# A change to a kernel

A Trainium2 kernel in raw Bass. Each change is traced through the code before it is run; then its result is given, and at the end why.

## The inputs

From the reference program:

~~~python
D_MODEL = 1024
BATCH = 1
SEQ = 256
DEPTH = 2
N_EVEN = (DEPTH + 1) // 2
N_ODD = DEPTH // 2
DN_ALPHA = (2.0 * DEPTH) ** 0.25
DN_BETA = (8.0 * DEPTH) ** -0.25
LN_EPS = 1e-5
NEG = -1e30
Q_BLOCK = 128
GM_WIDTH = D_MODEL // 2
GM_GROUPS = 4
GM_GROUP_DIM = GM_WIDTH // GM_GROUPS
GM_CHUNK = 128
MLA_HEADS = 8
MLA_NOPE = 64
MLA_ROPE = 32
MLA_V = 64
MLA_Q_RANK = D_MODEL // 4
MLA_KV_RANK = D_MODEL // 8
ROPE_BASE = 10000.0
AB_IN = 2 * GM_WIDTH + MLA_Q_RANK + MLA_KV_RANK + MLA_ROPE
AB_MIX = GM_WIDTH + MLA_HEADS * MLA_V
AB_SPLITS = (GM_WIDTH, 2 * GM_WIDTH, 2 * GM_WIDTH + MLA_Q_RANK,
             2 * GM_WIDTH + MLA_Q_RANK + MLA_KV_RANK)
NSA_HEADS = 16
NSA_GROUPS = 2
NSA_HPG = NSA_HEADS // NSA_GROUPS
NSA_DH = 64
NSA_CMP_LEN = 32
NSA_CMP_STRIDE = 16
NSA_CMP_HIDDEN = 256
NSA_SEL_LEN = 64
NSA_TOPK = 8
NSA_SEL_QBLOCK = 64
NSA_WINDOW = 512
NSA_BRANCHES = 3
NSA_KV = NSA_GROUPS * NSA_DH
C_MIX = NSA_HEADS * NSA_DH
NSA_FORCE = 1e4
MOE_GROUPS = 4
def setup_inputs(seed=0):
    out = dict(first_inputs(seed))
    for name, value in second_inputs(seed + 1).items():
        if name != "x":
            out[name + "_2"] = value
    return out
def setup_inputs(seed=0):
    import zlib
    import numpy as np
    out = dict(_drawn_inputs(seed))
    spreads = {}
    factors = {'ab_gm_ln_b': 7.038,
     'ab_mla_q_norm': 5.566,
     'ab_mla_kv_norm': 3.625,
     'c_cmp_pos': 3.972,
     'c_gate_b': 5.108,
     'moe_b_rg': 5.027,
     'moe_b_re': 5.488,
     'norm_mix_2': 7.652,
     'norm_ffn_2': 3.483,
     'attn_q_norm_2': 8.0,
     'attn_k_norm_2': 8.0,
     'moe_b_rg_2': 7.678,
     'moe_b_re_2': 6.547,
     'final_norm_2': 2.834}
    for name, (base, spread) in spreads.items():
        noise = np.random.default_rng([zlib.crc32(name.encode()), seed]).standard_normal(out[name].shape)
        drawn = base * np.exp(spread * noise) if base else spread * noise
        out[name] = __import__('jax').numpy.asarray(drawn.astype(out[name].dtype))
    for name, factor in factors.items():
        out[name] = (out[name] * factor).astype(out[name].dtype)
    return out
~~~

## The kernel

This version passes the check below. Parts that the changes do not touch are left out, as marked.

~~~python
from contextlib import ExitStack
import numpy as np
import concourse.bass as bass
from concourse import mybir
F32 = mybir.dt.float32
I32 = mybir.dt.int32
ALU = mybir.AluOpType
ACT = mybir.ActivationFunctionType
AX = mybir.AxisListType
P = 128
D = 1024
TOK = 256
TT = TOK // P
KC = D // P
# ... lines 15 to 35 left out
class Phase:
    def __init__(self, kind, layer, fn=0):
        self.kind, self.layer, self.fn = kind, layer, fn
        self.slot0 = 0
# ... lines 40 to 44 left out
    def slots(self):
        if self.kind == "moe":
            return ROUNDS * moe_slots(self.fn)
        return {"ab": 6, "nsa": 20, "mod": 0, "gqa": 18, "fourier": 2}[self.kind]
# ... lines 49 to 63 left out
ROWS_BY = {"gqa": 16, "fourier": 26}
def rows_before(moe, g):
    return sum(len(ns) for m in MOD_ROWS for h, ns in MOD_ROWS[m].items() if (m, h) < (moe, g))
class Place:
    def __init__(self, slot, use, after):
        self.slot, self.use, self.after = slot, use, after
def ring_places(plan):
    places = []
    last = {}
    uses = [0] * DEEP
    for ph in plan:
        if ph.kind == "moe":
            own = sorted(range(RING), key=lambda i: last.get(i, -1))
# ... lines 77 to 80 left out
        else:
            order = sorted(range(RING), key=lambda i: last.get(i, -1))
        rest = [i for i in order if i not in RETIRED.get(ph.moe, ())] if ph.kind == "moe" else order
        for n in range(ph.slots()):
            i = order[n] if n < len(order) else rest[(n - len(order)) % len(rest)]
            uses[i] += 1
            places.append(Place(i, uses[i], last.get(i)))
# ... lines 88 to 91 left out
def build_model(nc, a, out, plan):
    at = ring_places(plan)
    with ExitStack() as ctx:
# ... lines 95 to 100 left out
        XT = sb("XT", [P, KC, TOK])
# ... lines 102 to 107 left out
        early_rows = sb("early", [P, D])
# ... lines 109 to 118 left out
        before = sb("before", [P, P])
# ... lines 120 to 128 left out
        acc = ctx.enter_context(nc.psum_tensor("acc", [P, TT, D], F32))
# ... lines 130 to 134 left out
        full = [sem(f"slot{i}_full") for i in range(DEEP)]
# ... lines 136 to 156 left out
        S = {}
# ... lines 158 to 168 left out
        def slot(q):
            i = at[q].slot
            return ring[:, i, :] if i < RING else lent[i - RING]
        def slot_wait(eng, q):
            eng.wait_ge(full[at[q].slot], FILL * at[q].use)
# ... lines 174 to 176 left out
        def slot_fill(sp, q, parts):
            slot_free(sp, q)
            for dst, src in parts:
                sp.dma_start(dst, src).then_inc(full[at[q].slot], 16)
# ... lines 181 to 196 left out
        def source(ph):
            return X if ph.kind in ("ab", "nsa") or (ph.kind == "moe" and ph.fn == FN1) else HM
# ... lines 199 to 202 left out
        def input_wait(eng, ph, t=TT - 1):
# ... lines 204 to 217 left out
        def transpose_tensor(pe, src, ph):
            for t in range(TT):
                if ph.kind == "nsa":
# ... lines 221 to 276 left out
        def ln_vector(dve, ph, link, mixed=False):
# ... lines 278 to 366 left out
        m_xg = XT[:, :, 0:P]
# ... lines 368 to 373 left out
        m_yg = XT[:, :, P:TOK]
# ... lines 375 to 409 left out
        def router_tensor(pe, ph):
            src = source(ph)
            for t in range(TT):
# ... lines 413 to 421 left out
                for k in range(KC):
                    last = nc.tensor.matmul(pa[:, t, 0:NG + NE], XT[:, k, t * P:(t + 1) * P], wr[:, k, :], start=(k == 0), stop=(k == KC - 1))
# ... lines 424 to 503 left out
        def whole_sync(sp, ph, g):
            names = moe_names(ph)
            for i in range(moe_slots(ph.fn)):
                q = ph.slot0 + g * moe_slots(ph.fn) + i
                if at[q].after is None and at[q].slot >= RING:
                    lent_wait(sp, ph, at[q].slot)
                slot_free(sp, q)
                if across(ph.fn, g, i):
                    w, half, u = across(ph.fn, g, i)
                    src = names[w][g * SIDE:(g + 1) * SIDE].rearrange("j (h p u r) f -> h u p j (r f)", h=ph.fn // FN1, p=P, u=2)[half, u]
                    sp.dma_start(slot(q).rearrange("p (j f) -> p j f", j=SIDE), src).then_inc(full[at[q].slot], FILL)
# ... lines 515 to 517 left out
                sp.dma_start(slot(q).rearrange("p (j f) -> p j f", j=2), src).then_inc(full[at[q].slot], FILL)
        def lent_wait(sp, ph, i):
# ... lines 520 to 522 left out
            else:
                sp.wait_ge(s_out, mixer.out0 + mixer.nout)
                if mixer.kind == "nsa":
                    for n in (MODC - 2, MODC - 1):
                        sp.wait_ge(rows_moved[n % 2], rows_count(0, n))
        def round_sync(sp, ph, g, wait_free, fills, slot_of, inc):
            gate, up, down = moe_names(ph)
# ... lines 530 to 533 left out
            for i in range(n):
                dst = slot_of(i)
                wait_free(i)
                if i < n - n_down:
                    for m, w in enumerate((gate, up)):
# ... lines 539 to 547 left out
        def across_up_tensor(fn, rows, s0, bank, wait_full, free, slot_of, n, at_half=None):
# ... lines 549 to 626 left out
        def round_tensor(pe, ph, r, t, wait_full, free, slot_of, whole=False, g=None):
# ... lines 628 to 746 left out
        def moe_sync(sp, ph):
# ... lines 748 to 754 left out
            with sp.If(more > 0):
                sp.wait_ge(freed, ph.slot0 + PASS_AT * n)
# ... lines 757 to 766 left out
        def moe_tensor(pe, ph):
            n = moe_slots(ph.fn)
            router_tensor(pe, ph)
            def main_round(g):
                q = ph.slot0 + g * n
                round_tensor(pe, ph, R[0], g + ROUNDS * ph.moe, lambda i: slot_wait(pe, q + i), (freed, 1),
                             lambda i: slot(q + i), whole=True, g=g)
# ... lines 774 to 789 left out
        def moe_other(eng, ph, body):
            n = moe_slots(ph.fn)
            up = n - ph.fn // P
            def main_round(g):
                body(R[0], g + ROUNDS * ph.moe, g,
                     lambda e: e.wait_ge(freed, ph.slot0 + g * n + up - 2),
                     lambda e: e.wait_ge(freed, ph.slot0 + g * n + up),
                     lambda e: e.wait_ge(freed, ph.slot0 + g * n + n))
# ... lines 798 to 840 left out
        MODC = 6 * D // 512
# ... lines 842 to 848 left out
        part_copied, row_ps, row_copied = sem("part_copied"), sem("row_ps"), sem("row_copied")
        bias_loaded = sem("bias_loaded")
        rows_moved = [sem(f"rows_moved{i}") for i in range(2)]
        def rows_count(layer, n):
            done = 0
            for l in range(layer + 1):
                for m in range(n % 2, MODC if l < layer else n + 1, 2):
                    done += 32 if l == 0 and m < CTXC else 16
            return done
        def d_part(n, early):
            if early is None:
                return early_rows[:, n % 2 * 512:(n % 2 + 1) * 512]
            return work[:, 5120 + n % 2 * 512:5632 + n % 2 * 512] if n >= early else XT[:, 2 * (n % 2):2 * (n % 2) + 2, :].rearrange("p k c -> p (k c)")
        def w_mod_sync(sp, ph, layer):
            w = a["w_mod_2"][layer]
            for n in range(MODC):
                q = ph.slot_mod + n
                dst = slot(q).rearrange("p (k c) -> p k c", k=KC)
# ... lines 867 to 873 left out
        def between(block, ph, layer, early):
            def step(eng, i):
                n = early + i // 2
                if i % 2 and n < MODC:
                    block(eng, ph, layer, n, early)
            return step
        def block_tensor(pe, ph, layer, n, early):
            if n == 0:
                pe.wait_ge(cond_silu, layer + 1)
            else:
                pe.wait_ge(part_copied, MODC * layer + n)
            q = ph.slot_mod + n
            slot_wait(pe, q)
            w = slot(q).rearrange("p (k c) -> p k c", k=KC)
# ... lines 888 to 892 left out
        def block_scalar(act, ph, layer, n, early):
            act.wait_ge(freed, ph.slot_mod + n + 1)
            if n >= 2:
                act.wait_ge(rows_moved[n % 2], rows_count(layer, n - 2))
            nc.scalar.copy(d_part(n, early), d_bank).then_inc(part_copied, 1)
        def rows_pool(pool, layer, early):
            if layer:
                pool.wait_ge(row_ps, MODC + CTXC)
            pool.dma_start(mod_rows[64:64 + MODC, :], a["b_mod_2"][layer].rearrange("(n c) -> n c", c=512)).then_inc(bias_loaded, 16)
            for n in range(MODC):
                pool.wait_ge(part_copied, MODC * layer + n + 1)
                part = d_part(n, early)
# ... lines 905 to 907 left out
        flat_xt = XT[:, 0:4, :].rearrange("p k c -> p (k c)")
        def rows_tensor(pe, ph, g):
            blocks = MOD_ROWS.get(ph.moe, {}).get(g, ())
            if blocks:
                layer = int(ph.moe > 1)
                pe.wait_ge(bias_loaded, 16 * (layer + 1))
                for n in (MODC - 2, MODC - 1):
# ... lines 915 to 917 left out
        def rows_done(pe, ph, g):
            if g in MOD_ROWS.get(ph.moe, {}):
                pe.wait_ge(row_copied, rows_before(ph.moe, g) + 2)
        def rows_scalar(act, ph, g):
            blocks = MOD_ROWS.get(ph.moe, {}).get(g, ())
            if (ph.moe, g) == (1, 2):
                act.wait_ge(freed, ph.slot0 + 7)
            if (ph.moe, g) == (1, 6):
                act.wait_ge(cx_ready, 1)
            if (ph.moe, g) == (2, 1):
                act.wait_ge(freed, ph.slot0 + DEEP)
            for i, n in enumerate(blocks):
                act.wait_ge(row_ps, rows_before(ph.moe, g) + i + 1)
                dst = mod[:, n * 512:(n + 1) * 512] if n < MODC else c_mod[:, (n - MODC) * 512:(n - MODC + 1) * 512]
# ... lines 932 to 978 left out
        def stream_sync(sp, w, q0, n, kk, width):
            for i in range(n):
                dst = slot(q0 + i)[:, 0:kk * width].rearrange("p (k c) -> p k c", k=kk)
                src = weights_of(w, slice(0, width), kk, i)
                h = kk // 2
                slot_fill(sp, q0 + i, [(dst[:, 0:h, :], src[:, 0:h, :]), (dst[:, h:kk, :], src[:, h:kk, :])])
# ... lines 985 to 991 left out
        s_gated, s_out = sem("gated_inverse"), sem("heads_copied")
        def s_banks(i):
            return (pa, pb)[i % 2]
        CAUSAL = dict(e=t_e, more_blocks=None, width=lambda i: 6 * P, rows=[(0, 0, P), (P, 2, TOK)], blocks=[(0, 0), (P, P), (2 * P, 512), (3 * P, 512 + P), (512, TOK), (512 + P, 512 + TOK)])
        WHOLE = dict(e=t_e, more_blocks=None, width=lambda i: 8 * P, rows=[(0, 0, 512)], blocks=[(b * P, b * P) for b in range(8)])
        def pair_rows(v, lo, w):
            return v.rearrange("p (u c) -> p u c", u=2)[:, :, lo:lo + w]
        def att_tensor(pe, ph, sp):
            n0, n = ph.att0, ph.natt
            for i in range(n + 3):
                if i < n:
                    if i >= 2:
                        pe.wait_ge(s_exp, n0 + i - 1)
                    for dst, lhs, rhs, *first in sp["scores"](i, s_banks(i)):
                        last = nc.tensor.matmul(dst, lhs, rhs, start=first != [False], stop=True, skip_group_check=bool(first))
                    last.then_inc(s_done, 1)
                j = i - 2
                if 0 <= j < n:
                    pe.wait_ge(s_norm, n0 + j + 1)
                    if j >= 1:
                        pe.wait_ge(s_ptc, n0 + j)
                    for dst, src in sp["blocks"]:
                        last = nc.tensor.transpose(acc[:, 1, dst:dst + P], sp["e"][:, j % 2, src:src + P], ident[:, :])
                    if sp["more_blocks"]:
                        last = sp["more_blocks"](pe, j, last)
                    last.then_inc(s_pt, 1)
                j = i - 3
                if j >= 0:
                    pe.wait_ge(s_ptc, n0 + j + 1)
                    done = j // sp["per_pair"]
                    if j % sp["per_pair"] == 0 and done:
                        pe.wait_ge(s_out, ph.out0 + ph.nout - n // sp["per_pair"] + done)
                    for dst, lhs, rhs, first, end in sp["values"](j, sp["pt"][:, j % 2, :]):
                        last = nc.tensor.matmul(dst, lhs, rhs, start=first, stop=end, skip_group_check=True)
                    last.then_inc(s_pv, 1)
                if sp["extra"]:
                    sp["extra"](pe, i)
        def att_scalar(act, ph, sp):
            n0, n = ph.att0, ph.natt
            for i in range(n + 3):
# ... lines 1032 to 1050 left out
                if j >= 0 and j % sp["per_pair"] == sp["per_pair"] - 1:
                    act.wait_ge(s_pv, n0 + j + 1)
                    to, heads = sp["out"](j // sp["per_pair"])
                    nc.scalar.copy(to, heads).then_inc(s_out, 1)
                if sp["extra"]:
                    sp["extra"](act, i)
        def att_vector(dve, ph, sp):
            n0, n = ph.att0, ph.natt
            v = nc.vector
            for i in range(n + 1):
                if i < n:
                    dve.wait_ge(s_done, n0 + i + 1)
                    flat = s_banks(i)[:, :, :].rearrange("p a c -> p (a c)")
                    if sp["masked"]:
# ... lines 1065 to 1068 left out
                        dve.wait_ge(s_masked, ph.masked0 + i + 1)
                    if i >= 2:
                        dve.wait_ge(s_exp, n0 + i - 1)
                    for lo, k, width in sp["rows"]:
                        last = v.tensor_reduce(t_m[:, i % 2, k:k + 2], pair_rows(flat, lo, width), AX.X, ALU.max, negate=True)
                    last.then_inc(s_max, 1)
                j = i - 1
                if j >= 0:
                    dve.wait_ge(s_exp, n0 + j + 1)
                    sums = t_s[:, j % 2, 0:2 * len(sp["rows"])]
                    v.reciprocal(sums, sums).then_inc(s_sumr, 1)
                    dve.wait_ge(s_sumr, n0 + j + 1)
                    if sp["gate"]:
                        sums = sums.rearrange("p (t u) -> p t u", u=2)
                        v.tensor_tensor(sums, sums, sp["gate"](j), ALU.mult).then_inc(s_gated, 1)
                        dve.wait_ge(s_gated, j + 1)
                    for lo, k, width in sp["rows"]:
                        x = pair_rows(sp["e"][:, j % 2, :], lo, width)
                        last = v.tensor_tensor(x, x, bc(t_s[:, j % 2, k:k + 2].unsqueeze(2), [P, 2, width]), ALU.mult)
# ... lines 1088 to 1103 stand in the diff
            for h in range(2):
                for c in range(KC):
                    last = nc.tensor.matmul(acc[:, 1, h * 512:(h + 1) * 512], XT[:, c, P:TOK], row(c)[:, h * 512:(h + 1) * 512],
                                            start=(c == 0), stop=(c == KC - 1))
                    if c == 3 and h == 1:
                        last.then_inc(freed, 1)
                if h == 0:
                    last.then_inc(mix_half, 1)
            last.then_inc(freed, 1)
            pe.wait_ge(freed, q0 + 2)
            pe.sem_inc(mix_done, 1)
        NH, HD, NKV = 16, 64, 4
        NKEY = 2 * TOK
        area = Area(work)
        g_k = area.take(4, NKV, 2, HD)
        g_v = area.take(4, NKV * HD)
        g_hct = area.take(KC, TOK)
        g_q = g_hct
        g_tmp = area.take(D)
        g_cx = area.take(TT, D)
        area.at = 8480
        g_root = area.take(48)
# ... lines 1126 to 1136 left out
        def gqa_spec(extra=None, extra_vector=None):
            def scores(i, banks):
# ... lines 1139 to 1142 left out
            def values(i, weights):
# ... lines 1144 to 1148 left out
            def out(n):
                t, pair = 2 * n // PAIRS, 2 * n % PAIRS
                return XT[:, pair:pair + 2, t * P:(t + 1) * P], acc[:, 0, 0:TOK].rearrange("p (n c) -> p n c", c=P)
            return dict(WHOLE, scores=scores, values=values, masked=False, gate=None, per_pair=2, extra=extra, extra_vector=extra_vector,
                        out=out, pt=work[:, 0:2048].rearrange("p (a c) -> p a c", a=2))
        BLOCK_AT = {i: n for n, i in enumerate([1, 2, 3, 4, *range(7, MODC + 3)])}
# ... lines 1155 to 1157 left out
        def gqa_sync(sp, ph):
            stream_sync(sp, a["attn_w_qkv_2"][0], ph.slot0, 4, 2, D + 2 * NKV * HD)
            w_mod_sync(sp, ph, 1)
            stream_sync(sp, a["attn_w_o_2"][0], ph.slot_mod + MODC, 2, 4, D)
# ... lines 1162 to 1169 left out
        def gqa_tensor(pe, ph):
            def w_of(k):
                return slot(ph.slot0 + k // 2)[:, 0:3072].rearrange("p (k c) -> p k c", k=2)[:, k % 2, :]
            pe.wait_ge(R[0]["y_copied"], 2 * ROUNDS * 2 + START)
            for k in range(KC):
                if k % 2 == 0:
                    slot_wait(pe, ph.slot0 + k // 2)
# ... lines 1177 to 1183 left out
            for k in range(KC):
                for t in range(TT):
                    last = nc.tensor.matmul(acc[:, 0, t * 512:(t + 1) * 512], XT[:, k, t * P:(t + 1) * P], w_of(k)[:, D:D + 512],
                                            start=(k == 0), stop=(k == KC - 1))
            last.then_inc(kv_done, 1)
            for k in range(KC):
                for h in range(2):
                    last = nc.tensor.matmul(acc[:, 1, h * 512:(h + 1) * 512], XT[:, k, 0:P], w_of(k)[:, h * 512:(h + 1) * 512],
# ... lines 1192 to 1199 left out
            for k in range(KC):
                for h in range(2):
                    last = nc.tensor.matmul(acc[:, 0, h * 512:(h + 1) * 512], XT[:, k, P:TOK], w_of(k)[:, h * 512:(h + 1) * 512],
# ... lines 1203 to 1205 left out
            pe.wait_ge(q_ready, 1)
            for c in range(KC):
                last = nc.tensor.transpose(acc[:, 1, c * P:(c + 1) * P], HM[:, 0, c * P:(c + 1) * P], ident[:, :])
            last.then_inc(qt_ps, 1)
            pe.wait_ge(kt_copied, 2)
            pe.wait_ge(qt_copied, 2)
            pe.wait_ge(q_copied, TT)
            def extra(pe, i):
                if i in BLOCK_AT:
                    if i == 7:
                        pe.wait_ge(qt_copied, 4)
                    block_tensor(pe, ph, 1, BLOCK_AT[i], None)
                if i in TURN_AT:
                    h = TURN_AT[i]
                    if h == 0:
                        pe.wait_ge(part_copied, MODC + 4)
                        pe.wait_ge(q_ready, 2)
                    else:
                        pe.wait_ge(qt_copied, 3)
# ... lines 1225 to 1232 stand in the diff
                act.wait_ge(h_ready, TT * moe.lnh + t + 1)
                square_scalar(act, X[:, t, :], 32 + t, spare_bank, tile_squares)
            act.wait_ge(kv_done, 1)
            for t in range(TT):
                nc.scalar.copy(g_k[:, 2 + t, :, 0, :], pa[:, t, 0:256].rearrange("p (j e) -> p j e", j=NKV)).then_inc(cx_kv, 1)
                nc.scalar.copy(g_v[:, 2 + t, :], pa[:, t, 256:512]).then_inc(cx_kv, 1)
            transpose_scalar(act, ph.xt, XT)
            cond_scalar(act, ph, 1)
            act.wait_ge(q_done, 1)
            nc.scalar.activation(g_sq[0], acc[:, 1, :], ACT.Square).then_inc(q_squared, 1)
            nc.scalar.copy(HM[:, 0, :], acc[:, 1, :]).then_inc(q_copied, 1)
            act.wait_ge(kt_ps, 1)
            nc.scalar.copy(g_kt[:, 0:2, :], pa[:, :, :]).then_inc(kt_copied, 1)
            nc.scalar.copy(g_kt[:, 2:4, :], pb[:, :, :]).then_inc(kt_copied, 1)
            act.wait_ge(freed, ph.slot0 + 4)
            nc.scalar.activation(g_sq[1], acc[:, 0, :], ACT.Square).then_inc(q_squared, 1)
            nc.scalar.copy(HM[:, 1, :], acc[:, 0, :]).then_inc(q_copied, 1)
            act.wait_ge(qt_ps, 1)
            nc.scalar.mul(g_q[:, 0:4, 0:P], acc[:, 1, 0:512].rearrange("p (k c) -> p k c", c=P), HD ** -0.5).then_inc(qt_copied, 1)
            def extra(act, i):
                if i in BLOCK_AT:
                    block_scalar(act, ph, 1, BLOCK_AT[i], None)
                if i in TURN_AT:
                    turned, to = second_heads(TURN_AT[i])
                    act.wait_ge(qt_ps, 2 + TURN_AT[i])
                    nc.scalar.mul(to, turned, HD ** -0.5).then_inc(qt_copied, 1)
            att_scalar(act, ph, gqa_spec(extra))
        def gqa_vector(dve, ph, link):
# ... lines 1261 to 1264 left out
            transpose_vector(dve, ph.xt, XT)
# ... lines 1266 to 1321 left out
            def extra(dve, i):
                if i == 0:
                    rstd_wait(dve)
                    dve.wait_ge(q_copied, TT)
                    link(scale(1))
                elif i <= 3:
                    rotate(heads(1), 1, 0, (i - 1,))
                    if i == 3:
                        dve.sem_inc(q_ready, 1)
            att_vector(dve, ph, gqa_spec(extra_vector=extra))
# ... lines 1332 to 1347 left out
        def fourier_sync(sp, ph):
            stream_sync(sp, a["fourier_w_o_2"][0], ph.slot0, 2, 4, D)
        def ahead_pool(pool, ph):
            if plan[ph.i + 1].layer == 0:
                pool.wait_ge(freed, ph.slot0 + 6)
                pool.dma_start(g_cx, a["ctx_2"][0].rearrange("(t p) d -> p t d", p=P)).then_inc(cx_loaded, 16)
            else:
                pool.wait_ge(cx_ready, 1)
                for n in (MODC - 2, MODC - 1):
# ... lines 1357 to 1369 left out
            next_router_pool(pool, ph)
            tile_pows(pool, RMS_EPS)
        def fourier_tensor(pe, ph):
            pe.wait_ge(f_loaded, 32)
            for t in range(TT):
                pe.wait_ge(h_half, TT * (ph.h - 1) + t + 1)
                for c in range(KC):
                    if c == KC // 2:
                        input_wait(pe, ph, t)
                    to = (pa, pb)[c // 4][:, c // 2 % 2, c % 2 * TOK:(c % 2 + 1) * TOK]
                    last = nc.tensor.matmul(to, HM[:, t, c * P:(c + 1) * P], f_tab[:, t, 0:TOK],
                                            start=(t == 0 and c % 2 == 0), stop=(t == 1), skip_group_check=True)
                    if t == 1 and c % 2:
                        last.then_inc(f_ps, 1)
            for g in range(KC // 2):
                pe.wait_ge(f_copied, g + 1)
                for c in range(2 * g, 2 * g + 2):
                    for s, n, at_ in ((0, EVEN, 0), (1, ODD, EVEN)):
                        for i in range(2):
# ... lines 1389 to 1395 stand in the diff
                nc.scalar.copy(f_a[:, 2 * g:2 * g + 2, :], (pa, pb)[g // 2][:, g % 2, :].rearrange("p (c n) -> p c n", c=2)).then_inc(f_copied, 1)
        def fourier_vector(dve, ph, link):
            v = nc.vector
            for t in range(TT):
                modulate_vector(dve, link, 0, t, TT * (ph.h - 1) + t + 1, plan[ph.i - 2])
            for g in range(KC // 2):
                dve.wait_ge(f_done, g + 1)
                both = acc[:, g // 2, g % 2 * 512:(g % 2 + 1) * 512].rearrange("p (c n) -> p c n", c=2)
                even, odd = both[:, :, 1:P], both[:, :, EVEN:TOK]
                to = XT[:, 2 * g:2 * g + 2, :]
                v.tensor_copy(to[:, :, 0:EVEN:P], both[:, :, 0:EVEN:P])
                v.tensor_copy(f_odd[:, g], odd).then_inc(f_turned, 1)
                dve.wait_ge(f_turned, g + 1)
                for c in range(2):
                    v.tensor_tensor(to[:, c, 1:P], even[:, c], f_odd[:, g, c], ALU.subtract)
                    last = v.tensor_tensor(to[:, c, TOK - 1:P:-1], even[:, c], f_odd[:, g, c], ALU.add)
                last.then_inc(s_out, 1)
            mixed_vector(dve, ph, link)
        NM, NOPE, ROPE, MV = 8, 64, 32, 64
        HQ = NOPE + ROPE
        GW = D // 2
        NGM = GW // P
# ... lines 1418 to 1423 left out
        b_u = wide.take(NGM, TOK)
# ... lines 1425 to 1430 left out
        b_bs = area.take(NGM, P)
        area.at = 8720
        b_wst = area.take(NGM, P)
# ... lines 1434 to 1445 left out
        b_wuk = hm.take(NM * NOPE)
        b_wuv = hm.take(NM * MV)
        b_posi = hm.take(TT).bitcast(I32)
        area = Area(work)
        area.at = 6144
        b_rot = area.take(2, 512)
        b_ws = area.take(NGM, P)
        b_mask = area.take(P)
        B_EARLY, B_SMALL = 5, 6
        b_early, b_small = sem("mla_tables_loaded"), sem("mla_small_loaded")
        mla_done = sem("mla_tensor_done")
        MLA = {n: i + 1 for i, n in enumerate("lat_done ws_ps v_done latt_ps u_half uq_done uk_done gm_ps b_qkt up_done b_kt_ps".split())}
        gelu_v, k_read, q_turned, vals_copied = sem("gelu_v_ready"), sem("keys_read"), sem("mla_queries_turned"), sem("values_copied")
        pad_cleared = sem("padding_cleared")
        ws_ready = sem("mixing_ready")
        ang_ready, trig_ready, gelu_ready = sem("angles_ready"), sem("trig_ready"), sem("gelu_ready")
        vn_ready, gm_read = sem("gmlp_normed"), sem("gmlp_read")
        lat_ready, latt_copied = sem("latents_ready"), sem("latents_t_copied")
        up_copied = sem("up_copied")
# ... lines 1465 to 1471 stand in the diff
                        yield banks[:, u, 2 * t * P:(2 * t + 1) * P], ident[:, :], causal[:, :], t == 0
                for t in range(TT):
                    for u in range(2):
                        w = (t + 1) * P
                        yield banks[:, u, t * P:t * P + w], b_qt[:, 2 * i + u, t * P:(t + 1) * P], b_kt[:, 2 * i + u, 0:w], False
            def values(i, weights):
                for t in range(TT):
                    for u in range(2):
# ... lines 1480 to 1486 stand in the diff
            sp.wait_ge(b_small, 16 * B_SMALL)
            stream_sync(sp, a["ab_w_o"][0], ph.slot0 + 4, 2, 4, D)
        def ab_pool(pool, ph):
            pool.wait_ge(consts, CONSTS)
            nc.gpsimd.memset(b_qt[HQ:P, :, :], 0.0).then_inc(pad_cleared, 1)
            pool.wait_ge(pad_cleared, 1)
            nc.gpsimd.memset(b_kt[HQ:P, :, :], 0.0).then_inc(pad_cleared, 1)
            pool.wait_ge(pad_cleared, 2)
            pow_pool(pool, slice(2, 6))
            pow_pool(pool, slice(0, 2))
            pool.wait_ge(vn_ready, 1)
            gain_pool(pool, ph.ln, a["ln1_g"][0], a["ln1_b"][0])
            next_router_pool(pool, ph)
            tile_pows(pool, None)
        def ab_tensor(pe, ph):
            transpose_tensor(pe, X, ph)
            pe.wait_ge(xt_ready, 4 * (ph.xt + 1))
            def w_of(k):
                return slot(ph.slot0 + k // 2)[:, 0:2 * AB_IN].rearrange("p (k c) -> p k c", k=2)[:, k % 2, :]
            def mixing_in(h):
                for k in range(KC):
                    for m in (2 * h, 2 * h + 1):
                        last = nc.tensor.matmul(pa[:, h, (m % 2) * TOK:(m % 2 + 1) * TOK], w_of(k)[:, m * P:(m + 1) * P], XT[:, k, :],
# ... lines 1510 to 1513 left out
            for k in range(KC):
                if k % 2 == 0:
                    slot_wait(pe, ph.slot0 + k // 2)
                for t in range(TT):
                    last = nc.tensor.matmul(acc[:, t, 512:512 + LAT], XT[:, k, t * P:(t + 1) * P], w_of(k)[:, 2 * GW:AB_IN],
# ... lines 1519 to 1521 left out
            for g in range(NGM):
# ... lines 1523 to 1525 left out
            for k in range(KC):
                for t in range(TT):
                    last = nc.tensor.matmul(acc[:, t, 0:GW], XT[:, k, t * P:(t + 1) * P], w_of(k)[:, GW:2 * GW],
# ... lines 1529 to 1552 left out
            for g in range(NGM):
                for n in range(TT):
                    last = nc.tensor.matmul(pb[:, g // 2, (g % 2) * TOK + n * P:(g % 2) * TOK + (n + 1) * P],
                                            b_v[:, n, g * P:(g + 1) * P], b_wst[:, g, :], start=True, stop=True)
            last.then_inc(mla_done, 1)
            pe.wait_ge(q_turned, 1)
            for h in range(NM):
                for t in range(TT):
                    at = (h % 4) * TOK + t * P
                    last = nc.tensor.transpose(acc[0:HQ, h // 4, at:at + P], b_q[:, t, h, :], ident[:, :])
            last.then_inc(mla_done, 1)
            pe.wait_ge(gelu_ready, 1)
            for t in range(TT):
                last = nc.tensor.matmul(pa[:, t, :], b_latt[:, 2, t * P:(t + 1) * P], b_wuv, start=True, stop=True)
            last.then_inc(mla_done, 1)
            for bank, free in ((pb, gm_read), (pa, vals_copied)):
                pe.wait_ge(free, 1)
                for h in range(4):
                    for t in range(TT):
                        at = (h % 2) * TOK + t * P
                        last = nc.tensor.transpose(bank[0:HQ, h // 2, at:at + P], b_k[:, t, (h if bank is pa else 4 + h), :], ident[:, :])
# ... lines 1574 to 1581 stand in the diff
                    (b_ws, a["ab_gm_ws"][0].rearrange("g t s -> t g s")),
                    (b_qg, a["ab_mla_q_norm"][0].partition_broadcast(P)), (b_kvg, a["ab_mla_kv_norm"][0].partition_broadcast(P))):
                act.dma_start(dst, src).then_inc(b_early, 16)
            slot_wait(act, ph.slot0 + 3)
            for dst, src in (
                    (b_wuq, a["ab_mla_w_uq"][0].rearrange("(c p) n -> p c n", p=P)),
                    (b_wuk, a["ab_mla_w_uk"][0]), (b_wuv, a["ab_mla_w_uv"][0]),
                    (b_bs, a["ab_gm_bs"][0].partition_broadcast(P)),
                    (gain[:, 0:GW], a["ab_gm_ln_g"][0].partition_broadcast(P)), (gain[:, GW:D], a["ab_gm_ln_b"][0].partition_broadcast(P))):
                act.dma_start(dst, src).then_inc(b_small, 16)
            act.wait_ge(ang_ready, 1)
            nc.scalar.activation(b_sin, b_ang[:, 0, :, :], ACT.Sin)
            nc.scalar.activation(b_cos, b_ang[:, 1, :, :], ACT.Sin).then_inc(trig_ready, 1)
            act.wait_ge(mla_done, MLA["v_done"])
            for t in range(TT):
                last = nc.scalar.activation(b_v[:, t, :], acc[:, t, 0:GW], ACT.Gelu_apprx_tanh)
            last.then_inc(gelu_v, 1)
            act.wait_ge(mla_done, MLA["latt_ps"])
            nc.scalar.copy(b_latt, pb[:, :, :].rearrange("p a (m c) -> p (a m) c", m=2)[:, 0:3, :]).then_inc(latt_copied, 1)
# ... lines 1601 to 1607 left out
            act.wait_ge(freed, ph.slot0 + 4)
# ... lines 1609 to 1617 left out
            att_scalar(act, ph, ab_spec())
        def ab_vector(dve, ph, link):
            v = nc.vector
            for n in range(4):
                dve.wait_ge(xt_ps, 4 * ph.xt + n + 1)
                v.tensor_copy(*turned_half(XT, n // 2, n % 2)).then_inc(xt_ready, 1)
# ... lines 1624 to 1639 left out
            link(v.tensor_tensor(b_wst, pb[:, 1, :].rearrange("p (g t) -> p g t", g=NGM), bc(b_mask.unsqueeze(1), [P, NGM, P]), ALU.mult))
# ... lines 1641 to 1700 left out
            y = XT[:, 0:NGM, :]
            link(v.tensor_tensor(y.rearrange("p g (n t) -> p g n t", n=TT), pb[:, :, :].rearrange("p a (m n t) -> p (a m) n t", m=2, n=TT),
                                 bc(b_bs.unsqueeze(2), [P, NGM, TT, P]), ALU.add))
# ... lines 1704 to 1706 left out
            dve.sem_inc(s_out, 1)
            dve.wait_ge(mla_done, MLA["b_kt_ps"])
            v.tensor_copy(b_kt[0:HQ, 4:8, :], pb[0:HQ, :, :].rearrange("p a (h c) -> p (a h) c", h=2)).then_inc(b_qktc, 1)
            att_vector(dve, ph, ab_spec())
            ln_vector(dve, ph, link, mixed=True)
        SH, SG, SD = 16, 2, 64
# ... lines 1713 to 1749 left out
        def nsa_spec(extra=None, extra_vector=None):
            def scores(i, banks):
# ... lines 1752 to 1766 left out
            def values(i, weights):
# ... lines 1768 to 1779 left out
            return dict(CAUSAL, scores=scores, values=values, more_blocks=more_blocks, width=lambda i: (6 + i % 2 * 2) * P, masked=True,
                        per_pair=2, extra=extra, extra_vector=extra_vector, out=lambda n: (XT[:, n, :], acc[:, 0, 0:TOK]),
                        pt=work[:, 9200:11248].rearrange("p (a c) -> p a c", a=2),
                        gate=lambda i: n_gate[:, :, (i % 2 + 1) * SH + i // 2 * 2:(i % 2 + 1) * SH + i // 2 * 2 + 2])
        def nsa_sync(sp, ph):
            for i, w in enumerate((a["c_w_ck1"][0], a["c_w_cv1"][0])):
                stream_sync(sp, w, ph.slot0 + i, 1, CC, HID)
            stream_sync(sp, a["c_w_in"][0], ph.slot0 + 2, 4, 2, C_IN)
            w_mod_sync(sp, ph, 0)
            stream_sync(sp, a["c_w_o"][0], ph.slot_mod + MODC, 2, 4, D)
# ... lines 1790 to 1811 left out
        def nsa_tensor(pe, ph):
            transpose_tensor(pe, X, ph)
            pe.wait_ge(xt_ready, 4 * (ph.xt + 1))
            def w_of(k):
                return slot(ph.slot0 + 2 + k // 2)[:, 0:2 * C_IN].rearrange("p (k c) -> p k c", k=2)[:, k % 2, :]
            for k in range(KC):
                if k % 2 == 0:
                    slot_wait(pe, ph.slot0 + 2 + k // 2)
                w = w_of(k)
                end = dict(stop=(k == KC - 1), skip_group_check=True)
                for a_, c0 in ((1, SQ), (0, SQ + 2 * P)):
                    for i in range(2):
                        at_ = c0 + i * P * (2 - a_)
                        nc.tensor.matmul(pa[:, a_, i * TOK:(i + 1) * TOK], w[:, at_:at_ + P], XT[:, k, :], start=(k == 0 and i == 0), **end)
                for t in range(TT):
                    lat = XT[:, k, t * P:(t + 1) * P]
# ... lines 1828 to 1830 left out
            def queries(ms, end=False):
                for k in range(KC):
                    for m in ms:
                        last = nc.tensor.matmul(acc[:, m // 4, (m % 4) * TOK:(m % 4 + 1) * TOK], w_of(k)[:, m * P:(m + 1) * P], XT[:, k, :],
# ... lines 1835 to 1849 left out
            for i in range(2):
                slot_wait(pe, ph.slot0 + i)
            for c in range(CC):
                for i in range(2):
                    w = slot(ph.slot0 + i).rearrange("p (c n) -> p c n", c=CC)
# ... lines 1855 to 1864 left out
            pe.wait_ge(small, ph.small)
            for u in range(2):
                for c in range(2):
                    nc.tensor.matmul(pb[u * SD:(u + 1) * SD, 1, 0:SG * NB], n_w2[:, 0, c, :], n_hidt[:, c, 0:SG * NB], start=(c == 0), stop=(c == 1))
            for u in range(2):
                for g in range(SG):
                    for c in range(2):
                        last = nc.tensor.matmul(pb[u * CAP:u * CAP + NB, 1, (g + 1) * SD:(g + 2) * SD], n_hidt[:, c, CAP + g * NB:CAP + (g + 1) * NB],
                                                n_w2[:, 1, c, :], start=(c == 0), stop=(c == 1))
            last.then_inc(n_cps, 1)
            queries((5,)).then_inc(n_qps, 1)
            pe.wait_ge(n_ccp, 2)
            pe.wait_ge(n_kcp, 1)
            pe.wait_ge(n_qcp, 2)
            block_scores(0)
            queries((6, 7), end=True)
            pe.wait_ge(n_qcp, 4)
            block_scores(1)
            pe.wait_ge(n_seen, 2)
# ... lines 1884 to 1891 stand in the diff
            for g in range(SG):
                for u in range(2):
                    last = nc.scalar.copy(n_kt[u * SD:(u + 1) * SD, :, g, :], pa[g * SD:(g + 1) * SD, 0, :].rearrange("p (i c) -> p i c", i=2))
            last.then_inc(n_kcp, 1)
            act.wait_ge(n_gin, 1)
            nc.scalar.activation(n_gate, n_gate, ACT.Sigmoid).then_inc(n_gout, 1)
            def scaled(b):
                if b < 3:
                    act.wait_ge(n_qps, b + 1)
                else:
                    act.wait_ge(freed, ph.slot0 + 6)
                nc.scalar.mul(n_qt[:, 2 * b:2 * b + 2, :], acc[:, b // 2, b % 2 * 512:(b % 2 + 1) * 512].rearrange("p (k c) -> p k c", c=TOK),
                              SD ** -0.5).then_inc(n_qcp, 1)
            def block_exp(g):
                act.wait_ge(n_xin, g + 1)
                e = n_e[:, :, g * GH:(g + 1) * GH, :].rearrange("p t h n -> p t (h n)")
                nc.scalar.activation(e, e, ACT.Exp).then_inc(n_xout, 1)
            scaled(0)
            act.wait_ge(freed, ph.slot0 + 2)
# ... lines 1911 to 1917 left out
            def extra(act, i):
                if i == 1:
                    block_exp(1)
                if 1 <= i <= MODC:
                    block_scalar(act, ph, 0, i - 1, 0)
            att_scalar(act, ph, nsa_spec(extra))
        def nsa_vector(dve, ph, link):
            v = nc.vector
            transpose_vector(dve, ph.xt, XT)
# ... lines 1927 to 1981 left out
            def extra(dve, i):
                if i == 0:
                    block_max(1)
                if i == 3:
                    block_sum(1)
                if i == 4:
                    block_weights(1)
            att_vector(dve, ph, nsa_spec(extra_vector=extra))
# ... lines 1990 to 1992 left out
        final = last_ph.kind not in ("ab", "nsa") and last_ph.fn != FN1
        @block.sync
        def _(sp):
# ... lines 1996 to 1998 left out
            for ph in plan:
                if ph.kind != "mod":
                    dict(ab=ab_sync, nsa=nsa_sync, gqa=gqa_sync, fourier=fourier_sync, moe=moe_sync)[ph.kind](sp, ph)
# ... lines 2002 to 2009 left out
        def _(pool):
            tables_pool(pool, Link(pool, poo))
            for ph in plan:
# ... lines 2013 to 2024 left out
                elif ph.kind != "mod":
                    dict(ab=ab_pool, nsa=nsa_pool, gqa=gqa_pool, fourier=fourier_pool)[ph.kind](pool, ph)
# ... lines 2027 to 2030 left out
        def _(pe):
            pe.sem_inc(xfreed, CREDIT)
            for r in R:
                for s in r.values():
                    pe.sem_inc(s, START)
            for ph in plan:
                if ph.kind == "moe":
                    moe_tensor(pe, ph)
                elif ph.kind != "mod":
                    dict(ab=ab_tensor, nsa=nsa_tensor, gqa=gqa_tensor, fourier=fourier_tensor)[ph.kind](pe, ph)
        @block.scalar
        def _(act):
            for ph in plan:
                if ph.kind == "moe":
# ... lines 2045 to 2048 left out
                    transpose_scalar(act, ph.xt, XT, 4)
# ... lines 2050 to 2052 left out
                    moe_other(act, ph, lambda r, t, g, gate, up, every: round_scalar(act, ph, r, t, g, gate, every))
                    if ph.fn == FN2:
                        summed_squares_scalar(act, ph)
                elif ph.kind != "mod":
                    dict(ab=ab_scalar, nsa=nsa_scalar, gqa=gqa_scalar, fourier=fourier_scalar)[ph.kind](act, ph)
        @block.vector
        def _(dve):
# ... lines 2060 to 2062 left out
            for ph in plan:
                if ph.kind == "moe":
                    router_vector(dve, ph, link)
                    moe_other(dve, ph, lambda r, t, g, gate, up, every: round_vector(dve, ph, link, r, t, g, up, every))
                    if ph.fn == FN1:
                        ln_vector(dve, ph, link)
                elif ph.kind != "mod":
                    dict(ab=ab_vector, nsa=nsa_vector, gqa=gqa_vector, fourier=fourier_vector)[ph.kind](dve, ph, link)
# ... lines 2071 to 2080 left out
def make_plan(kinds):
    plan = []
    slot = 0
    moe = xt = h = ln = small = att = out_ = masked = mix = x = 0
    for i, (kind, layer, fn) in enumerate(kinds):
        ph = Phase(kind, layer, fn)
        ph.i = i
        block1 = kind in ("ab", "nsa") or fn == FN1
        if not block1 and kind != "mod":
            h += 1
        ph.narrow = sum(q.fn == FN1 for q in plan)
        ph.slot0, ph.moe, ph.xt, ph.h, ph.ln, ph.att0, ph.out0, ph.masked0 = slot, moe, xt, h, ln, att, out_, masked
        ph.natt = {"ab": 4, "nsa": 16, "gqa": 16}.get(kind, 0)
        ph.slot_mod = slot + {"nsa": 6, "gqa": 4}.get(kind, 0)
        ph.nout = {"ab": 5, "nsa": 8, "gqa": 8, "fourier": 4}.get(kind, 0)
        small += 16 * {"ab": 0, "nsa": 9, "moe": 0, "gqa": 0, "fourier": 0, "mod": 0}[kind]
        ph.small = small
        slot += ph.slots()
        moe += kind == "moe"
        xt += {"mod": 0, "fourier": 0, "gqa": 1}.get(kind, 1)
        att += ph.natt
        out_ += ph.nout
        masked += ph.natt if kind == "nsa" else 0
        ln += kind not in ("mod", "gqa")
        ph.lnh = h
        h += block1
        ph.mix = mix
        mix += kind in ("ab", "nsa", "gqa", "fourier")
        if block1:
            x = TT
        ph.x0 = x
        x += TT if kind in ("gqa", "fourier") else 0
# ... lines 2113 to 2135 left out
KINDS = [("ab", 0, 0), ("moe", 0, FN1), ("nsa", 1, 0), ("moe", 1, FN1),
         ("mod", 0, 0), ("gqa", 0, 0), ("moe", 0, FN2), ("mod", 1, 0), ("fourier", 1, 0), ("moe", 1, FN2)]
# ... lines 2138 to 2160 left out
~~~

## The check

Each version is built for the chip and then run in the instruction-level simulator with its race detector on. The run must end, and the outputs must be finite and agree with the reference within bounds. A version can fail by a data race, a semaphore race, a deadlock, NaN or inf, wrong values, a read of memory that it has not written, or a refusal by the build. The simulator fills memory that was never written with NaN and refuses most reads of bytes that still belong to an earlier tile. The race detector takes semaphore waits and drains, with what follows from them, as order. Queue order serves between TensorE's matmuls and transposes, except in the row-tile case below; on another engine it does not order a compute instruction's write after an earlier compute instruction's read, whatever the distance. It also counts as data races, when nothing orders them, two engines on one PSUM bank and 32-partition quadrant, reads included; two matmuls from different row tiles of one tiling mode into one bank and quadrant; and two Pool instructions in which different Q7 cores both read or both write the same 16 partitions, the cores being counted from each operand's start partition. A wait on an engine's compute instruction covers its earlier compute instructions. Most reads of SBUF or PSUM bytes last written under another tensor's name are refused, padding included.

## Change 1, to the kernel above

~~~diff
--- before.py
+++ after.py
@@ -1088,16 +1088,26 @@
                     last.then_inc(s_norm, 1)
                 if sp["extra_vector"]:
                     sp["extra_vector"](dve, i)
-        def out_tensor(pe, ph, q0, grouped=False):
+        def heads_ready(ph, t, c):
+            if ph.kind == "ab":
+                return ph.out0 + max(1, c - 2)
+            if ph.kind == "nsa":
+                return ph.out0 + c + 1
+            return ph.out0 + (ph.nout // 2 * t + c // 2 + 1 if ph.kind == "gqa" else max(2, c // 2 + 1))
+        def out_row(q0, c):
+            return slot(q0 + c // 4).rearrange("p (k c) -> p k c", k=4)[:, c % 4, :]
+        def early_out_tensor(pe, ph, q0, chunks):
+            for c in chunks:
+                pe.wait_ge(s_out, heads_ready(ph, 0, c))
+                slot_wait(pe, q0 + c // 4)
+                nc.tensor.matmul(acc[:, 0, 512:D], XT[:, c, 0:P], out_row(q0, c)[:, 512:D], start=(c == 0), stop=(c == KC - 1))
+        def out_tensor(pe, ph, q0, early=0):
             def row(c):
-                return slot(q0 + c // 4).rearrange("p (k c) -> p k c", k=4)[:, c % 4, :]
-            pe.wait_ge(s_out, ph.out0 + (2 if grouped else ph.nout))
-            for c in range(KC):
-                if grouped and c in (4, 6):
-                    pe.wait_ge(s_out, ph.out0 + c // 2 + 1)
-                if c % 4 == 0:
+                return out_row(q0, c)
+            for h in (1, 0):
+                for c in range(0 if h == 0 else early, KC):
+                    pe.wait_ge(s_out, heads_ready(ph, 0, c) if h else ph.out0 + ph.nout)
                     slot_wait(pe, q0 + c // 4)
-                for h in range(2):
                     last = nc.tensor.matmul(acc[:, 0, h * 512:(h + 1) * 512], XT[:, c, 0:P], row(c)[:, h * 512:(h + 1) * 512],
                                             start=(c == 0), stop=(c == KC - 1))
             last.then_inc(mix_done, 1)
@@ -1225,8 +1235,12 @@
                     for c in range(4):
                         last = nc.tensor.transpose(second_heads(h)[0][:, c, :], HM[:, 1, (4 * h + c) * P:(4 * h + c + 1) * P], ident[:, :])
                     last.then_inc(qt_ps, 1)
+                if i in OUT_AT:
+                    pe.wait_ge(part_copied, 2 * MODC)
+                    early_out_tensor(pe, ph, ph.slot_mod + MODC, OUT_AT[i])
+            OUT_AT = {16: (0, 1), 17: (2,)}
             att_tensor(pe, ph, gqa_spec(extra))
-            out_tensor(pe, ph, ph.slot_mod + MODC)
+            out_tensor(pe, ph, ph.slot_mod + MODC, early=3)
         def gqa_scalar(act, ph):
             moe = plan[ph.i - 2]
             for t in range(TT):
@@ -1389,7 +1403,7 @@
                             last = nc.tensor.matmul(acc[:, c // 4, (c % 4) * TOK + at_:(c % 4) * TOK + at_ + n], waves(i, s, c % 2),
                                                     f_a[:, 2 * g + i, at_:at_ + n], start=(c % 2 == 0 and s == 0 and i == 0), stop=(i == 1), skip_group_check=True)
                 last.then_inc(f_done, 1)
-            out_tensor(pe, ph, ph.slot0, grouped=True)
+            out_tensor(pe, ph, ph.slot0)
         def fourier_scalar(act, ph):
             for g in range(KC // 2):
                 act.wait_ge(f_ps, g + 1)
@@ -1465,7 +1479,7 @@
         b_qktc = sem("mla_qkt_copied")
         TWO_PI = (6.28125, 1.93500518798828125e-3, 3.0198368e-7)
         MAGIC = 1.5 * 2.0 ** 23
-        def ab_spec():
+        def ab_spec(extra=None):
             def scores(i, banks):
                 for t in range(TT):
                     for u in range(2):
@@ -1480,7 +1494,7 @@
                         w = TOK - t * P
                         yield (acc[u * MV:(u + 1) * MV, 0, t * P:TOK], b_vals[:, t, (2 * i + u) * MV:(2 * i + u + 1) * MV],
                                weights[:, t * 512 + u * w:t * 512 + (u + 1) * w], t == 0, t == 1)
-            return dict(CAUSAL, scores=scores, values=values, masked=False, gate=None, per_pair=1, extra=None, extra_vector=None, out=lambda n: (XT[:, NGM + n, :], acc[:, 0, 0:TOK]),
+            return dict(CAUSAL, scores=scores, values=values, masked=False, gate=None, per_pair=1, extra=extra, extra_vector=None, out=lambda n: (XT[:, NGM + n, :], acc[:, 0, 0:TOK]),
                         pt=work[:, 4096:6144].rearrange("p (a c) -> p a c", a=2))
         def ab_sync(sp, ph):
             stream_sync(sp, a["ab_w_in"][0], ph.slot0, 4, 2, AB_IN)
@@ -1574,8 +1588,11 @@
                 last.then_inc(mla_done, 1)
             pe.wait_ge(b_qktc, 3)
             pe.wait_ge(pad_cleared, 2)
-            att_tensor(pe, ph, ab_spec())
-            out_tensor(pe, ph, ph.slot0 + 4)
+            OUT_AT = {1: (0,), 2: (1,), 3: (2,), 4: (3, 4), 5: (5,)}
+            def extra(pe, i):
+                early_out_tensor(pe, ph, ph.slot0 + 4, OUT_AT.get(i, ()))
+            att_tensor(pe, ph, ab_spec(extra))
+            out_tensor(pe, ph, ph.slot0 + 4, early=6)
         def ab_scalar(act, ph):
             for dst, src in (
                     (b_posi, a["pos_cols"]), (b_freq, a["freqs"][0].partition_broadcast(P)),
@@ -1884,8 +1901,12 @@
             def extra(pe, i):
                 if 1 <= i <= MODC:
                     block_tensor(pe, ph, 0, i - 1, 0)
+                if i == MODC + 1:
+                    pe.wait_ge(part_copied, MODC)
+                early_out_tensor(pe, ph, ph.slot_mod + MODC, OUT_AT.get(i, ()))
+            OUT_AT = {MODC + 1: (0,), MODC + 2: (1,), MODC + 3: (2, 3), MODC + 4: (4,), MODC + 5: (5, 6)}
             att_tensor(pe, ph, nsa_spec(extra))
-            out_tensor(pe, ph, ph.slot_mod + MODC)
+            out_tensor(pe, ph, ph.slot_mod + MODC, early=7)
         def nsa_scalar(act, ph):
             transpose_scalar(act, ph.xt, XT)
             act.wait_ge(n_first, 1)
~~~

### Trace

1. Hunks in diff order.
 - `out_tensor` loses `grouped`. It now runs half h=1 (`acc[:, 0, 512:D]`) from chunk `early`, then h=0 (`acc[:, 0, 0:512]`) from chunk 0. New helpers are `heads_ready`, `out_row` and `early_out_tensor`; they touch `s_out`, `full[...]`, XT and the ring.
 - gqa: early chunks at i=16 (0, 1) and i=17 (2), after `part_copied` reaches 2*MODC; early=3.
 - fourier: the plain call with early=0.
 - ab: `ab_spec(extra)`, OUT_AT over i=1..5, early=6.
 - nsa: OUT_AT over i=13..17, a `part_copied` wait at 13, early=7.

2. Banks. `acc` is [128, 2, 1024] fp32, which is four 2 KiB banks: A0 = acc[:,0,0:512], A1 = acc[:,0,512:D], and A2 and A3 = acc[:,1,:]. The early group lives in A1. In `att_tensor`, the transposes go to `acc[:, 1, dst:dst + P]` (A2, A3). The printed ab values go to `acc[u*MV..., 0, t*P:TOK]` (A0), and the `out` lambdas of all three specs read `acc[:, 0, ...0:TOK]` (A0). Scores go to `pa` and `pb`. Does any start=True land in A1 while the early group is open? By the Trainium skill's PSUM page, a first matmul clears bits only in its own bank and quadrants, so values in A0 do not disturb A1. The remaining candidates for A1 are `d_bank` and `second_heads`.

3. nsa, `d_bank`. Its definition is left out; suppose it is A1. `block_tensor` runs for 1 <= i <= 12 with n = i-1, and `block_scalar` reads it, then increments `part_copied`. At i=13, `pe.wait_ge(part_copied, MODC)` requires 12 increments, which means all of layer 0's blocks. Every ACT read of the bank is therefore complete before the first early matmul. No later block exists, so the open group is not cleared.

4. gqa, the same bank. BLOCK_AT's keys are 1..4 and 7..14, twelve in all. The last block is at i=14 and OUT_AT begins at 16. The wait is `part_copied` 24 = 12 + 12, the exact total. `second_heads` is drained by `if i == 7: pe.wait_ge(qt_copied, 4)`, provided its turns fall in the gap at 5 and 6. TURN_AT's line is left out, but the waits for MODC + 4 and for `qt_copied` 3 match that placement. The q projection into acc[:,0] is read by ACT under `q_copied`, and `pe.wait_ge(q_copied, TT)` precedes attention. A1 is free.

5. ab, A1 before i=1. The query transposes fill acc[0:HQ, 0, 0:1024], A1 included. Their copy must precede use of `b_qt`, and `pe.wait_ge(b_qktc, 3)` stands before attention. One increment is DVE's b_kt copy; the other increments are unseen, but the scores need the same copy. Earlier readers of the latents in A1 had to finish before those transposes overwrote it. No printed attention step touches A1.

6. `heads_ready` for ab. The increments are one `dve.sem_inc(s_out, 1)` for y = XT[:, 0:4], then four ACT copies into XT[:, 4+n]. max(1, c-2) gives c=0..3 → 1, 4 → 2, 5 → 3, 6 → 4, 7 → 5. Chunk 4 needs y plus head copy 0, which is 2: correct. Could an ACT increment satisfy the wait at 1 ahead of DVE's? ACT's first copy needs `s_pv`, hence PE past `b_qktc` 3. DVE supplies one of those three increments after its sem_inc, so the order is fixed. The wait protecting y before the sem_inc is in lines left out and is untouched.

7. ab progress. The loop is i=0..6. At i=1, 2, 3 chunks 0, 1, 2 need only 1. At i=4 chunk 4 needs 2, but the values at j=1 have already waited for 5-4+1 = 2. At i=5 chunk 5 needs 3, equal to the j=2 wait. Slots slot0+4 and +5 are filled by sync after `b_small` reaches 96, from six ACT DMAs issued near the start of `ab_scalar`, so nothing depends on out_tensor. Chunks 0..5 appear once each, and early=6 continues. `ab_scalar` calls `ab_spec()` with extra None, so ACT does not run the hook.

8. nsa progress. ACT copy n follows the `s_pv` of j=2n+1, issued by PE at i=2n+4. Chunk 0 is ready after i=4 (used at 13), chunk 4 after 12 (used at 16), chunk 5 after 14 and chunk 6 after 16 (both used at 17). The value wait at j=14, i=17, is 8-8+7 = 7, the same as chunk 6's c+1 = 7. There is no cycle. Chunks 0..6 appear once; early=7. The w_o slots' earlier users are freed by PE's projections and by blocks up to i=12, before the slot waits at 13 and 16.

9. gqa progress. Copies n=0..3 fill chunks 2n and 2n+1 of columns 0:P, and n=4..7 fill P:TOK, since pair and t come from 2n modulo and over PAIRS (eight pairs for sixteen heads). c//2+1 gives chunks 0, 1 → 1 and chunk 2 → 2; both copies precede i=16. PE reads columns 0:P while ACT writes P:TOK, so the bytes are disjoint. The last `part_copied` is by ACT at its i=14, which needs PE only through i=14; `rows_moved` for it comes from pool copies of earlier blocks. All mod slots are freed by then, so w_o can arrive.

10. fourier. Group g=0 uses A0, g=1 A1, g=2 A2 and g=3 A3; DVE increments `s_out` on the last op of each g. h=1 waits 2,2,2,2,3,3,4,4. Value 2 covers the reads of A1 and chunks 0..3; 3 and 4 cover chunks 4-5 and 6-7. h=0 waits for nout = 4, so A0 is free and all of XT is ready.

11. The tail. Does h=0 overwrite A0 under ACT's last head copy? The wait `ph.out0 + ph.nout` closes this. `mix_done` now rides on the h=0, c=7 matmul. Matmuls complete in program order, so A1 is complete too. The t=1 loop reads `XT[:, c, P:TOK]` after that full wait and writes A2 and A3 only. Their `pt` copies were awaited through `s_ptc` for the last j. `freed` increments stay in the t=1 loop, after all t=0 reads of both slots, so early reads cannot meet a refill.

12. Build matters. K=128 stationary XT and a 512-wide moving row give one full bank. start appears only at c=0 and stop at c=7, for each half. The A1 group stays open across other banks' groups; the earlier code also kept two bank groups open together. The full-array matmul and the 64-column values go to different banks. OUT_AT is bound before `att_tensor` calls the closure, and `row` still exists for the t=1 loop.

13. Weighing. No order, count or bank fault is found. The riskiest access is the first early matmul into A1 in nsa and gqa, closed by the `part_copied` waits of 12 and 24; in ab it is closed by `b_qktc` 3. The residue is in unseen lines: `more_blocks`, the nsa values, `d_bank` and `spare_bank`. The forecast is that this version passes.

Verdict before the run: it passes the check (chance of passing: 87 in 100).

### Result

The version passed the check.

## Why change 1 passed

A near version failed with a data race:

~~~text
PsumBankConflict: PSUM bank conflict (core 0): Activation READ(acc) and the earlier PE WRITE(acc) both use PSUM bank 0, partitions 0-31, and nothing orders them: the earlier instruction is PE instruction #227 and engine Activation is only synchronized with PE instructions through #220.
Prior Instruction I-1907 :  PE Matmult wait:S[heads_copied]>=4 out=[dt.float32@acc_set:[[2048, 128], [1, 512]]] in=[dt.float32@ring_set+22528:[[24576, 128], [1, 512]], dt.float32@XT_set+1536:[[2048, 128], [1, 128]]] start_tensor_calc=False stop_tensor_calc=False tile_size=(128, 128) tile_position=(0, 0) 
[cut]
~~~

From that version to this one:

~~~diff
--- before.py
+++ after.py
@@ -1105,14 +1105,11 @@
             def row(c):
                 return out_row(q0, c)
-            for c in range(KC):
-                pe.wait_ge(s_out, heads_ready(ph, 0, c))
-                if c % 4 == 0:
+            for h in (1, 0):
+                for c in range(0 if h == 0 else early, KC):
+                    pe.wait_ge(s_out, heads_ready(ph, 0, c) if h else ph.out0 + ph.nout)
                     slot_wait(pe, q0 + c // 4)
-                for h in range(2):
-                    if h == 0 or c >= early:
-                        last = nc.tensor.matmul(acc[:, 0, h * 512:(h + 1) * 512], XT[:, c, 0:P], row(c)[:, h * 512:(h + 1) * 512],
-                                                start=(c == 0), stop=(c == KC - 1))
+                    last = nc.tensor.matmul(acc[:, 0, h * 512:(h + 1) * 512], XT[:, c, 0:P], row(c)[:, h * 512:(h + 1) * 512],
+                                            start=(c == 0), stop=(c == KC - 1))
             last.then_inc(mix_done, 1)
-            pe.wait_ge(s_out, ph.out0 + ph.nout)
             for h in range(2):
                 for c in range(KC):
~~~

The fragile place is bank 0, `acc[:, 0, 0:512]`. The attention values land there and ACT's `nc.scalar.copy(to, heads).then_inc(s_out, 1)` reads it, while `out_tensor` later writes its h=0 half there. What keeps it right is that every h=0 matmul waits for `ph.out0 + ph.nout`, so the last head copy is done. The h=1 half uses the other bank, `acc[:, 0, 512:D]`, and can follow `heads_ready`.

The near version ran both halves under `heads_ready(ph, 0, c)`, which in ab says only that XT's chunk c is filled. Its message shows this. `XT_set+1536` is chunk 6 (6 × 256), and `heads_copied` >= 4 is max(1, 6-2) in ab, whose total is 5. The ACT read is likely the fourth head copy, which makes the fifth increment. ACT is synchronized through PE #220, likely the last value matmul; with early=6 the h=0 matmuls of chunks 0 to 6 are then the next seven, ending at #227.

The message gives the rule: a PE write and an ACT read of one bank and the same partitions need an order. The PSUM page states the same hazard per bank and quadrant.

The trace in hindsight. The forecast was right. Step 11 decided it: it asked whether h=0 overwrites A0 under ACT's last head copy and closed that with `ph.out0 + ph.nout`, the wait that the near version placed only after its h=0 matmuls of `XT[:, c, 0:P]`. Steps 3 and 4 rested on a guess that `d_bank` is A1 and, for step 4, on TURN_AT's left-out line. Step 5 leaned on unseen `b_qktc` increments, step 6 on unseen waits before the sem_inc. The pass settles the doubts listed in step 13 for the simulator only; the chip was not run.

To carry over. When an output projection starts before attention ends, check two conditions for each matmul: that its input chunk is written, and that its destination PSUM bank has no reader left. A wait for the first need not give the second.
